# A change to a kernel

A Trainium2 kernel in raw Bass. Each change is traced through the code before it is run; then its result is given, and at the end why.

## The inputs

From the reference program:

~~~python
D_MODEL = 2048
BATCH = 1
SEQ = 256
DEPTH = 1
DEC_BATCH = 8
DEC_SEQ = 4
PAST_LEN = 2048
PAGE_SIZE = 128
D_MIX = D_MODEL
D_MLSTM = D_MIX // 2
N_HEADS = 4
HEAD_DIM = D_MLSTM // N_HEADS
D_CONV = D_MIX - D_MLSTM
CONV_WIDTH = 31
D_FF = 5632
CHUNK = 64
EPS = 1e-6
FFN_RES = 0.5
D_IN = 4 * D_MLSTM + 2 * D_CONV + 2 * N_HEADS
kernel_name = "hymba_mlstm_conformerconv_macaron_step"
_drawn_inputs = setup_inputs
def setup_inputs(seed: int = 0) -> dict:
    key = jax.random.key(seed)
    ks = iter(jax.random.split(key, 40))
    nrm = lambda shape, s: jax.random.normal(next(ks), shape, jnp.float32) * s
    gain = lambda shape: 1.0 + nrm(shape, 0.05)
    Lr = DEPTH
    b_f = jnp.broadcast_to(jnp.linspace(3.0, 6.0, N_HEADS, dtype=jnp.float32), (Lr, N_HEADS)) + nrm((Lr, N_HEADS), 0.01)
    return {
        "x_prompt": nrm((BATCH, SEQ, D_MODEL), 1.0),
        "x_sample": nrm((DEC_BATCH, DEC_SEQ, D_MODEL), 1.0),
        "state_mlstm_C": nrm((Lr, DEC_BATCH, N_HEADS, HEAD_DIM, HEAD_DIM), 0.1),
        "state_mlstm_n": nrm((Lr, DEC_BATCH, N_HEADS, HEAD_DIM), 0.1),
        "state_mlstm_m": nrm((Lr, DEC_BATCH, N_HEADS), 1.0),
        "state_conv": nrm((Lr, DEC_BATCH, CONV_WIDTH - 1, D_CONV), 0.5),
        "g_ffn1_pre": gain((Lr, D_MODEL)),
        "w_ffn1_gate": nrm((Lr, D_MODEL, D_FF), D_MODEL ** -0.5),
        "w_ffn1_up": nrm((Lr, D_MODEL, D_FF), D_MODEL ** -0.5),
        "w_ffn1_down": nrm((Lr, D_FF, D_MODEL), D_FF ** -0.5),
        "g_ffn1_post": gain((Lr, D_MODEL)),
        "g_mix_pre": gain((Lr, D_MODEL)),
        "w_in": nrm((Lr, D_MODEL, D_IN), D_MODEL ** -0.5),
        "b_igate": nrm((Lr, N_HEADS), 0.1),
        "b_fgate": b_f,
        "w_dw": nrm((Lr, CONV_WIDTH, D_CONV), CONV_WIDTH ** -0.5),
        "b_dw": nrm((Lr, D_CONV), 0.02),
        "g_conv_ln": gain((Lr, D_CONV)),
        "b_conv_ln": nrm((Lr, D_CONV), 0.02),
        "w_out": nrm((Lr, D_MIX, D_MODEL), D_MIX ** -0.5),
        "g_mix_post": gain((Lr, D_MODEL)),
        "g_ffn2_pre": gain((Lr, D_MODEL)),
        "w_ffn2_gate": nrm((Lr, D_MODEL, D_FF), D_MODEL ** -0.5),
        "w_ffn2_up": nrm((Lr, D_MODEL, D_FF), D_MODEL ** -0.5),
        "w_ffn2_down": nrm((Lr, D_FF, D_MODEL), D_FF ** -0.5),
        "g_ffn2_post": gain((Lr, D_MODEL)),
    }
def setup_inputs(seed=0):
    import zlib
    import numpy as np
    out = dict(_drawn_inputs(seed))
    spreads = {}
    factors = {'b_dw': 3.473, 'b_conv_ln': 7.614, 'g_ffn2_post': 3.455}
    for name, (base, spread) in spreads.items():
        noise = np.random.default_rng([zlib.crc32(name.encode()), seed]).standard_normal(out[name].shape)
        drawn = base * np.exp(spread * noise) if base else spread * noise
        out[name] = __import__('jax').numpy.asarray(drawn.astype(out[name].dtype))
    for name, factor in factors.items():
        out[name] = (out[name] * factor).astype(out[name].dtype)
    return out
~~~

## The kernel

This version passes the check below. Parts that the changes do not touch are left out, as marked.

~~~python
from contextlib import ExitStack
import concourse.bass as bass
import concourse.mybir as mybir
import numpy as np
F32 = mybir.dt.float32
F32R = mybir.dt.float32r
ALU = mybir.AluOpType
ACT = mybir.ActivationFunctionType
AX_X = mybir.AxisListType.X
P = 128
D_MODEL = 2048
D_FF = 5632
SEQ = 256
NB, NT = 8, 4
NS = NB * NT
TOK = SEQ + NS
H, DH = 4, 256
DC = DH // P
D_MLSTM = H * DH
D_CONV = D_MODEL - D_MLSTM
TAPS = 31
HIST = TAPS - 1
EPS = 1e-6
XC = D_MODEL // P
# ... lines 25 to 52 left out
GAINS = ("g_ffn1_pre", "g_ffn1_post", "g_mix_pre", "g_mix_post", "g_ffn2_pre", "g_ffn2_post")
V_TAP = len(GAINS) * XC
V_BDW = V_TAP + CC * TAPS
V_GLN = V_BDW + CC
V_BLN = V_GLN + CC
VEC = V_BLN + CC
R_BM, R_EM, R_WI, R_GK, ROWS = 0, TOK, 2 * TOK, 2 * TOK + NS, 3 * TOK + NS
PADT = 1 + SEQ + NB * (1 + NT)
UP_W = HIST + SEQ + NB * (HIST + NT)
DEC_AT = HIST + SEQ
DEC_W = HIST + NT
# ... lines 64 to 77 left out
Q_GROUP = 4
# ... lines 79 to 108 left out
        self.eng, self.sem, self.base, self.k, self.i, self.per = eng, sem, 0, 0, None, 0
# ... lines 110 to 118 left out
def hybrid_layer_kernel(nc, stream, x_in, vecs, gate_w, gate_vec, c_in, n_in, conv_in,
                        y_out, cp_out, np_out, cs_out, ns_out, m_out, conv_out):
    with ExitStack() as ctx:
        def sb(name, shape, dt=F32):
            return ctx.enter_context(nc.sbuf_tensor(name, shape, dt))
        def sem(name):
            return ctx.enter_context(nc.semaphore(name))
# ... lines 126 to 130 left out
        vec = sb("vec", [P, VEC])
# ... lines 132 to 179 left out
        vs = place("vs", [P, DH])
        wt = place("wt", [P, SEQ + P + NS])
        st = place("st", [P, SEQ + P + NS])
        col = place("col", [P, 6, H])
        qw = place("qw", [P, DC, 2, NS])
        assert arena[0] <= y_end, (arena, y_end)
        arena[0] = y_end
        gt = place("gt", [H, 5, TOK], F32, arena[0])
        vm_at = arena[0]
        gwt_at = vm_at + 4 * 5 * TOK
        gwt = place("gwt", [P, XC, GATE_M], F32, gwt_at)
        assert gwt_at + 4 * XC * GATE_M <= vm_at + 4 * NB * DH
        vm = place("vm", [P, NB, DH], F32R)
        late_kv = place("late_kv", [P, 2, 2, H * DH], F32, xl_at)
        late_c = place("late_c", [P, H, DC, DH], F32, vm_at)
        upad_at = arena[0]
        upad = place("upad", [P, 2, UP_W])
        prod_at = arena[0]
        prod = place("prod", [P, NT, NB, TAPS])
        lnb = place("lnb", [P, 7, TOK], F32, upad_at)
        assert upad_at + 4 * 7 * TOK <= arena[0]
        mask4 = place("mask4", [P, 4, NB], F32, prod_at)
        rows = place("rows", [H, R_GK], F32, prod_at)
        both = place("both", [NS + H, SEQ + P], F32, prod_at + 4 * R_GK)
        assert prod_at + 4 * (R_GK + SEQ + P) <= arena[0]
        n0 = place("n0", [P, H, DC, NB])
        nns = place("nns", [P, H, DC, NB])
        nnp = place("nnp", [P, H, DC])
        nred = place("nred", [P, DC, NB])
        ntmp = place("ntmp", [P, DC, NB])
        mask = place("mask", [P, NB])
        qwn = place("qwn", [P, DC, NS])
        cap = place("cap", [P, NS])
        turn = place("turn", [P, 2])
        sel = place("sel", [P, NS + H])
        gv = place("gv", [H, 2 + NB])
        mout = place("mout", [H, 1 + NB])
        assert arena[0] <= nc.sbuf_usable_end, (arena, nc.sbuf_usable_end)
        rowc, rowg = both[0:H, :], both[NS:NS + H, :]
        def squares(h):
            flat = prod[:, :, :, :].rearrange("p t b k -> p (t b k)") if h < H - 1 else bc[:, 0, :]
            return flat[:, 0:DC * SEQ].rearrange("p (c s) -> p c s", c=DC)
        key_squares = qkvo[:, 2, :, :].rearrange("p c t -> p (c t)")[:, 0:DC * SEQ].rearrange("p (c s) -> p c s", c=DC)
        ysum = rpost
        own = bass.AP(ident, 0, [[P, P], [Q_GROUP * NT, NB // Q_GROUP], [NS + NT, Q_GROUP], [1, NT]])
        qct = sq[:, :, :].rearrange("p a t -> p (a t)")[:, 0:DH]
# ... lines 226 to 231 stand in the diff
        gain_landed, first_landed, first_hi, first_lo = (sem("gain_landed"), sem("first_landed"), sem("first_hi"),
                                                         sem("first_lo"))
        vec_landed, small_landed = sem("vec_landed"), sem("small_landed")
        gates_landed, gates_scaled = sem("gates_landed"), sem("gates_scaled")
        sel_zero, sel_ready = sem("sel_zero"), sem("sel_ready")
        gates_part, gates_kept, gates_done, gates_read = (sem("gates_part"), sem("gates_kept"), sem("gates_done"),
                                                          sem("gates_read"))
        hi_ready = sem("hi_ready")
        lo_ready = [sem(f"lo_ready{s}") for s in range(SLOTS)]
        piece_done = sem("piece_done")
        tile_evicted = sem("tile_evicted")
        consts_ready = sem("consts_ready")
        x_hi, x_ready, x_new = sem("x_hi"), sem("x_ready"), sem("x_new")
        sq_ready, ssq_added, ssq_clear, sq_rest = sem("sq_ready"), sem("ssq_added"), sem("ssq_clear"), sem("sq_rest")
        xsq_ready, xsq_sum, t_ready = sem("xsq_ready"), sem("xsq_sum"), sem("t_ready")
        norm_sum, norm_sd = sem("norm_sum"), sem("norm_sd")
        norm_fac, norm_row, rstd_ready, rpost_ready = (sem("norm_fac"), sem("norm_row"), sem("rstd_ready"),
                                                       sem("rpost_ready"))
        y_scaled, y_new, y_pool, pool_t = sem("y_scaled"), sem("y_new"), sem("y_pool"), sem("pool_t")
        sig_ready, gated, h_f32, h_hi, h_ready = (sem("sig_ready"), sem("gated"), sem("h_f32"),
                                                  sem("h_hi"), sem("h_ready"))
        dve_chain, pool_chain = sem("dve_chain"), sem("pool_chain")
        pads_ready, gf_ready, az_ready, e_ready, ln_ready = (sem("pads_ready"), sem("gf_ready"), sem("az_ready"),
                                                             sem("e_ready"), sem("ln_ready"))
        args_ready, rows_ready, m_ready = sem("args_ready"), sem("rows_ready"), sem("m_ready")
        rows_stored, bc_landed = sem("rows_stored"), [sem(f"bc_landed{n}") for n in range(2)]
        both_zero, colT_done, col_ready = sem("both_zero"), sem("colT_done"), sem("col_ready")
        hist_landed, sigb_ready, u_ready = sem("hist_landed"), sem("sigb_ready"), sem("u_ready")
        tap_chain, red_ready, prod_ready = sem("tap_chain"), sem("red_ready"), sem("prod_ready")
        conv_done, ysum_added = sem("conv_done"), sem("ysum_added")
        w_exp, w_ready, wz_ready, mask_ready = sem("w_exp"), sem("w_ready"), sem("wz_ready"), sem("mask_ready")
        tr_done, dec_hi, dec_lo, vm_ready, tr_evicted = (sem("tr_done"), sem("dec_hi"), sem("dec_lo"),
                                                         sem("vm_ready"), sem("tr_evicted"))
        kv4_ready = sem("kv4_ready")
        qw_ready, den_ready = sem("qw_ready"), sem("den_ready")
        qc_done, qc_evicted, cu_done, cu_evicted = (sem("qc_done"), sem("qc_evicted"), sem("cu_done"),
                                                    sem("cu_evicted"))
        sc_done, st_ready, num_done, rden_ready, ro_ready = (sem("sc_done"), sem("st_ready"), sem("num_done"),
                                                             sem("rden_ready"), sem("ro_ready"))
        osig_ready, hm_ready, hm_hi, mix_ready, kg_ready = (
            sem("osig_ready"), sem("hm_ready"), sem("hm_hi"), sem("mix_ready"), sem("kg_ready"))
        c_landed, out_stored, small_stored = sem("c_landed"), sem("out_stored"), sem("small_stored")
        m_stored, conv_stored, cs_stored, cp_stored = (sem("m_stored"), sem("conv_stored"), sem("cs_stored"),
                                                       sem("cp_stored"))
        ln_sum, ln_cent, ln_sq, ln_pair, ln_sqsum = (sem("ln_sum"), sem("ln_cent"), sem("ln_sq"), sem("ln_pair"),
                                                     sem("ln_sqsum"))
        ln_var, ln_sd, ln_t, ln_sig, ln_silu, ln_hi, conv_ready = (
            sem("ln_var"), sem("ln_sd"), sem("ln_t"), sem("ln_sig"), sem("ln_silu"), sem("ln_hi"), sem("conv_ready"))
        out0_done = sem("out0_done")
# ... lines 281 to 286 stand in the diff
        k_turned, k_stored, late_landed = sem("k_turned"), sem("k_stored"), sem("late_landed")
        late_done, late_copied = sem("late_done"), sem("late_copied")
        block = ctx.enter_context(nc.Block())
        def gain(name, c):
            k = GAINS.index(name) * XC + c
            return vec[:, k:k + 1]
        def padded(row, k):
            if k == 0:
                return row[:, 1:1 + SEQ]
            return row[:, 1 + SEQ:PADT].rearrange("h (b t) -> h b t", b=NB)[:, :, 1:1 + NT]
        def resets(row):
            return row[:, 1 + SEQ:PADT].rearrange("h (b t) -> h b t", b=NB)[:, :, 0:1]
        def compact(row, k):
            if k == 0:
                return row[:, 0:SEQ]
            return row[:, SEQ:TOK].rearrange("h (b t) -> h b t", b=NB)
        def four(ap):
            return ap.unsqueeze(2).broadcast_to([P, DC, P // NS, NS])
        g_f, g_az, g_e, g_arg, g_wi = (gt[:, k, :] for k in range(5))
        def conv_a(h, j):
            return scr[:, j if h == 0 else 0, :]
        def conv_b(h, j):
            return scr[:, 5 + j if h == 0 else 1, :]
        def conv_sig(h, j):
            return scr[:, 2 + j if h == 0 else 2, :]
        def up_prompt(j, n, off=0):
            return upad[:, j, off:off + n]
        def up_dec(j, n, off=0):
            return upad[:, j, DEC_AT:UP_W].rearrange("p (b w) -> p b w", b=NB)[:, :, off:off + n]
        @block.sync
        def _(sp):
            def x_group(n):
                a, b = X_GROUPS[n]
                sp.dma_start(x[:, a:b, :], x_in[:, a:b, :]).then_inc(x_landed[n], 16)
            sp.dma_start(vec[:, 0:XC], vecs[:, 0:XC]).then_inc(gain_landed, 16)
            sp.dma_start(raw[:, 0, 0:FIRST * P], stream[0][:, 0:FIRST * P]).then_inc(first_landed, 16)
            x_group(1)
            sp.dma_start(raw[:, 0, FIRST * P:PIECE], stream[0][:, FIRST * P:PIECE]).then_inc(landed[0], 16)
            sp.dma_start(raw[:, 1, 0:HALF], stream[1][:, 0:HALF]).then_inc(half_landed, 16)
            sp.dma_start(raw[:, 1, HALF:PIECE], stream[1][:, HALF:PIECE]).then_inc(landed[1], 16)
            x_group(2)
            sp.dma_start(raw[:, 2, :], stream[2]).then_inc(landed[2], 16)
            x_group(3)
            x_group(4)
            sp.dma_start(raw[:, 3, :], stream[3]).then_inc(landed[3], 16)
            for s in range(SLOTS):
# ... lines 333 to 335 left out
            sp.dma_start(vec[:, XC:VEC], vecs[:, XC:VEC]).then_inc(vec_landed, 16)
# ... lines 337 to 368 left out
        def _(pe):
# ... lines 370 to 453 left out
            def post_norm(stage, banks):
# ... lines 455 to 463 left out
                for b in banks:
                    for c, lo in enumerate(BLOCKS):
                        mm = pe.transpose(bank[b][:, lo:lo + P], nfac[:, c:c + 1].broadcast_to([P, P]), ident[:, :])
# ... lines 467 to 512 left out
            def gate_parts():
# ... lines 514 to 517 left out
                for r in range(XC // Q_GROUP):
                    for j in range(Q_GROUP):
                        mm = pe.matmul(bank[7][GATE_M * j:GATE_M * (j + 1), 0:TOK], gwt[:, r * Q_GROUP + j, :],
                                       x[:, r * Q_GROUP + j, :], start=r == 0, stop=r == XC // Q_GROUP - 1,
# ... lines 522 to 558 left out
            def query_memory(h):
                pe.wait_ge(c_landed, 16 * (h + 1))
                pe.wait_ge(qw_ready, h + 1)
                pe.wait_ge(tap_chain, 2 * TAPS * (h + 1))
                if h == H - 1:
                    pe.wait_ge(ln_t, CC)
                for r in range(NB // Q_GROUP):
                    for c in range(DC):
                        for j in range(Q_GROUP):
                            mm = pe.matmul(bank[4][NS * j:NS * (j + 1), 0:DH], qw[:, c, r, :],
                                           C[:, r * Q_GROUP + j, c, :], start=(r + c == 0),
                                           stop=(r == NB // Q_GROUP - 1 and c == DC - 1), skip_group_check=True,
# ... lines 571 to 579 left out
            def attend(h):
# ... lines 581 to 583 left out
                if h:
                    pe.wait_ge(mix_ready, 2 * h)
# ... lines 586 to 673 left out
            for n in range(4 * early):
# ... lines 675 to 678 left out
                if j == 0:
                    piece_start(OUT_P + p, 0, None)
                    pe.wait_ge(mix_ready, early)
# ... lines 682 to 697 left out
            pe.wait_ge(mix_ready, 2 * H)
# ... lines 699 to 725 left out
        def _(act):
            def split_hi(g, per=0, i=None):
# ... lines 728 to 732 left out
                act.activation(whi[:, g % SLOTS, :], raw[:, g % SLOTS, :], ACT.Copy).then_inc(hi_ready, 1)
# ... lines 734 to 743 left out
            def early_operands(pre, post):
                act.activation(scr[:, 0, :], x[:, 0, :], ACT.Copy, scale=gain(pre, 0)).then_inc(old_first, 1)
                act.activation(y[:, 1, :], y[:, 1, :], ACT.Copy, scale=gain(post, 1)).then_inc(y_second, 1)
            def x_operands(g, pre, stage, splits):
                n_new, n_x = (XC - 2) * stage, XC * (stage + 1)
                act.wait_ge(norm_row, 2 * stage + 2)
                act.activation(rpost[:, :], bank[5][:, 0:TOK], ACT.Copy).then_inc(rpost_ready, 1)
                for c in range(1, XC):
# ... lines 752 to 754 left out
                    if c == 1:
                        act.wait_ge(x_ready, n_x + 1)
                        act.activation(x[:, 0, :], bank[6][:, 0:TOK], ACT.Copy).then_inc(x_first, 1)
# ... lines 758 to 761 left out
                    act.activation(xh[:, c, :], x[:, c, :], ACT.Copy, scale=gain(pre, c)).then_inc(x_hi, 1)
# ... lines 763 to 766 left out
            def first_operands():
# ... lines 768 to 770 left out
                def high(c):
                    group = [a <= c < b for a, b in X_GROUPS].index(True)
                    act.wait_ge(x_landed[group], 16)
                    act.activation(xh[:, c, :], x[:, c, :], ACT.Copy, scale=gain("g_ffn1_pre", c)).then_inc(x_hi, 1)
# ... lines 775 to 777 left out
                act.activation(whi[:, 0, 0:FIRST * P], raw[:, 0, 0:FIRST * P], ACT.Copy).then_inc(first_hi, 1)
# ... lines 779 to 782 left out
                act.activation(whi[:, 0, FIRST * P:PIECE], raw[:, 0, FIRST * P:PIECE], ACT.Copy).then_inc(hi_ready, 1)
                act.wait_ge(half_landed, 16)
                act.activation(whi[:, 1, 0:HALF], raw[:, 1, 0:HALF], ACT.Copy).then_inc(half_hi, 1)
                act.wait_ge(landed[1], 16)
                act.activation(whi[:, 1, HALF:PIECE], raw[:, 1, HALF:PIECE], ACT.Copy).then_inc(hi_ready, 1)
# ... lines 788 to 796 left out
            def ffn(g, T, f_from, sq_from, norm_at):
                for half, n in enumerate(FF_HALVES):
                    def gate_up(i, T, f, k, before, after):
# ... lines 800 to 808 left out
                        act.activation(hh[:, k, :], scr[:, 4, :], ACT.Copy).then_inc(h_hi, 1)
# ... lines 810 to 843 left out
            def down_body(g, T, tiles, n, per, i, half, sq_from, d0, norm_at):
                t = 0
                for p in range(per):
                    split_hi(g + p + LOOK, per, i)
                    if (p + 1) * CH >= (t + 1) * n:
                        if half == 1:
# ... lines 850 to 865 left out
                            if norm_at == 5:
                                act.activation(y[:, c, :], src, ACT.Copy, scale=gain("g_ffn2_post", c))\
                                   .then_inc(y_scaled, 1)
                            elif c == XC - 1:
                                act.activation(y[:, c, :], src, ACT.Copy).then_inc(tile_evicted, 1)
# ... lines 871 to 885 left out
            def gate_rows():
# ... lines 887 to 891 left out
                act.activation(rowg[:, SEQ:SEQ + P].rearrange("h (j i) -> h j i", i=NS),
                               g_arg[:, 0:NS].unsqueeze(1).broadcast_to([H, P // NS, NS]), ACT.Exp).then_inc(rows_ready, 1)
# ... lines 894 to 918 left out
            def spread_rows(h):
                act.dma_start(bc[:, h % 2, :], row_copy[h:h + 1, :].broadcast_to([P, ROWS])).then_inc(bc_landed[h % 2], 16)
            def head_part(h, k):
# ... lines 922 to 930 left out
                    spread_rows(0)
                    spread_rows(1)
                if k == 9:
                    if h == 0:
                        act.wait_ge(col_ready, 1)
                        act.wait_ge(wz_ready, 1)
                    else:
                        act.wait_ge(st_ready, h)
                    act.wait_ge(bc_landed[h % 2], 16 * (h // 2 + 1))
                    act.activation(wt[:, 0:SEQ], bc[:, h % 2, R_BM:R_BM + SEQ], ACT.Exp, bias=col[:, 0, h:h + 1])
                    act.activation(wt[:, SEQ:SEQ + P], bc[:, h % 2, R_BM + P:R_BM + SEQ], ACT.Exp, bias=col[:, 2, h:h + 1])
                    act.wait_ge(cap_added, h + 1)
                    act.activation(wt[:, SEQ + P:SEQ + P + NS], wt[:, SEQ + P:SEQ + P + NS], ACT.Exp,
                                   bias=col[:, 4, h:h + 1]).then_inc(w_exp, 1)
                if k == 8:
                    act.wait_ge(tile_evicted, tile_of(h, "v1") + 1)
                    for n in range(2):
                        last = act.activation(kv4[:, n, :, :].rearrange("p c (j t) -> p c j t", j=P // NS),
                                              four(qkvo[:, 1 + n, :, SEQ:TOK]), ACT.Copy)
                    last.then_inc(kv4_ready, 1)
                if k == 10:
                    act.wait_ge(tr_done, h + 1)
                    if h:
                        act.wait_ge(cu_done, NB * h)
                    act.wait_ge(turn_ready, 2)
                    if h:
                        act.wait_ge(qc_evicted, h)
                    act.activation(vs[:, :], bank[7][:, 0:DH], ACT.Copy, scale=turn[:, 1:2])
                    act.activation(v4[:, :], bank[7][:, 0:DH], ACT.Copy, scale=col[:, 5, h:h + 1])
                    act.activation(k4[:, :], bank[7][:, DH:2 * DH], ACT.Copy).then_inc(dec_hi, 1)
                if k == 10:
                    act.wait_ge(v_turned, h + 1)
                    store_squares(turned_v, h, squares(h), v_stored)
                if k == 12:
                    act.wait_ge(v_stored, 64 * (h + 1))
                    if h:
                        act.wait_ge(num_done, 3 * h)
                    for t in range(2):
                        half = turned_v[4 * t:4 * t + 4, :, :, h, :, :].rearrange("j b c i a -> (j b) c (i a)")
                        act.dma_start(vtok[:, t, :].rearrange("p (c e) -> p c e", c=DC), half).then_inc(v_landed, 16)
                if k == 19:
                    act.wait_ge(k_turned, h + 1)
                    store_squares(turned_k, h, key_squares, k_stored)
                if k in (12, 13):
                    act.wait_ge(dec_lo, h + 1)
                    act.wait_ge(mask_ready, 1)
# ... lines 977 to 982 stand in the diff
            def gate_part(h, o):
                if o in (2, 4):
                    e = o // 2 - 1
                    act.wait_ge(tile_evicted, tile_of(h, f"o{e}") + 1)
                    if h:
                        act.wait_ge(hm_ready, 2 * h)
                    elif e == 0:
                        act.wait_ge(u_ready, 3)
                    act.activation(qkvo[:, 3, e, :], scr[:, 3, :], ACT.Sigmoid).then_inc(osig_ready, 1)
                if o in ((7, 7) if h == H - 1 else (5, 7)):
                    for e in (0, 1) if h == H - 1 else ((o - 5) // 2,):
                        act.wait_ge(hm_ready, 2 * h + e + 1)
                        act.activation(mh[:, h * DC + e, :], bank[5 + e][:, 0:TOK], ACT.Copy).then_inc(hm_hi, 1)
            def ln_part(p):
                if p == MIX - 6:
                    act.wait_ge(conv_stored, 16 * H)
                    act.wait_ge(u_ready, 2 * H)
                    act.wait_ge(ln_cent, 1)
                    act.activation(lnb[:, 0:4, :], yc[:, 0:4, :], ACT.Square).then_inc(ln_sq, 1)
                    act.wait_ge(ln_cent, 2)
                    act.activation(lnb[:, 4:7, :], yc[:, 4:7, :], ACT.Square).then_inc(ln_sq, 1)
                    act.activation(scr[:, 0, :], yc[:, 7, :], ACT.Square).then_inc(ln_sq, 1)
                if p == MIX - 3:
                    act.wait_ge(ln_var, 1)
                    act.activation(scr[:, 2, :], scr[:, 1, :], ACT.Sqrt).then_inc(ln_sd, 1)
                if p in (MIX - 2, MIX - 1):
                    for c in range(4 * (p - MIX + 2), 4 * (p - MIX + 3)):
                        act.wait_ge(ln_t, c + 1)
                        out = lnb[:, c, :] if c < 7 else scr[:, 0, :]
                        act.activation(out, yc[:, c, :], ACT.Sigmoid, bias=vec[:, V_BLN + c:V_BLN + c + 1])\
                           .then_inc(ln_sig, 1)
                if p in (MIX + 1, MIX + 2):
                    n = p - MIX - 1
                    act.wait_ge(piece_done, OUT_P)
                    act.wait_ge(ln_silu, 4 * (n + 1))
                    act.activation(xh[:, 4 * n:4 * n + 4, :], yc[:, 4 * n:4 * n + 4, :], ACT.Copy).then_inc(ln_hi, 1)
            for p in range(MIX_FROM, MIX + 8):
                split_hi(HEAD_P + p + LOOK)
                if p == MIX_FROM:
                    load_table(2, ACT.Sqrt)
                    act.wait_ge(gates_part, 1)
                    act.activation(scr[:, 4, :], bank[7][:, 0:TOK], ACT.Copy).then_inc(gates_kept, 1)
                    pre_root(2)
                    load_table(7, ACT.Exp)
                if p == 9:
                    gate_logs()
                if p == 12:
# ... lines 1030 to 1032 left out
                    act.dma_start(m_out[:, 0:NT], mout[:, 0:NT]).then_inc(m_stored, 16)
                    act.dma_start(m_out[:, NT:1 + NB], mout[:, NT:1 + NB]).then_inc(m_stored, 16)
# ... lines 1035 to 1039 left out
            def out_squares(t, first, i):
                act.wait_ge(tile_evicted, at(OUT_T + t + 1, 4, i))
                act.wait_ge(ssq_added, at(SQ_BUFS + XC - 1 + t - 1, 4, i))
                if first:
                    act.wait_ge(mix_ready, 2 * H)
# ... lines 1045 to 1063 left out
            act.activation(y[:, XC - 1, :], last, ACT.Copy).then_inc(tile_evicted, 1)
# ... lines 1065 to 1071 left out
            def store_memory(h):
                act.wait_ge(late_done, h + 1)
                act.activation(late_c[:, h, :, :].rearrange("p c e -> p (c e)"), bank[LATE_BANK[h]][:, :], ACT.Copy)\
# ... lines 1075 to 1078 left out
            act.activation(rpost[:, :], bank[5][:, 0:TOK], ACT.Copy).then_inc(rpost_ready, 1)
# ... lines 1080 to 1082 left out
        def _(dve):
# ... lines 1084 to 1130 left out
            def residual(g, stage, T, post, pre):
# ... lines 1132 to 1134 left out
                dve.scalar_tensor_tensor(out=t, in0=y[:, 0, :], scalar=gain(post, 0), in1=bank[4][:, 0:TOK],
                                         op0=ALU.mult, op1=ALU.mult).then_inc(t_ready, 1)
                dve.wait_ge(t_ready, n_t + 1)
# ... lines 1138 to 1141 left out
                dve.tensor_tensor(t, t, x[:, 0, :], ALU.add).then_inc(t_ready, 1)
                dve.wait_ge(t_ready, n_t + 2)
                dve.scalar_tensor_tensor(out=xl[:, 0, :], in0=t, scalar=gain(pre, 0), in1=xh[:, 0, :].bitcast(F32),
                                         op0=ALU.mult, op1=ALU.subtract).then_inc(x_ready, 1)
                for m, c in enumerate(range(2, XC)):
# ... lines 1147 to 1156 left out
                    dve.scalar_tensor_tensor(out=t, in0=y[:, c, :], scalar=gain(post, c), in1=bank[4][:, 0:TOK],
                                             op0=ALU.mult, op1=ALU.mult).then_inc(t_ready, 1)
                    dve.wait_ge(t_ready, n_t + m + 3)
# ... lines 1160 to 1165 left out
            def last_residual():
                dve.wait_ge(norm_row, 5)
                dve.wait_ge(y_scaled, LAST_GROUPS[-1][1])
                for n, (a, b) in enumerate(LAST_GROUPS):
# ... lines 1170 to 1172 left out
                    row = bank[4][:, 0:TOK].unsqueeze(1).broadcast_to([P, b - a, TOK])
# ... lines 1174 to 1285 left out
            dve.wait_ge(small_landed, 32)
# ... lines 1287 to 1315 left out
                for k in range(2):
                    last = dve.scalar_tensor_tensor(out=padded(row, k), in0=compact(g_f, k), scalar=0.0,
                                                    in1=compact(log_f, k), op0=ALU.min, op1=ALU.subtract)
            link(last)
            dve.wait_ge(tile_evicted, EARLY_T + 1)
            dve.tensor_tensor_scan(b_run, one[:, :], lfb[:, :], 0.0, ALU.mult, ALU.add)
            link(dve.tensor_tensor_scan(mrun[:, :], lfm[:, :], igp[:, :], 0.0, ALU.add, ALU.max))
            for k in range(2):
                dve.tensor_tensor(compact(rows[:, R_BM:R_BM + TOK], k), padded(b_run, k), padded(mrun, k), ALU.subtract)
            dve.wait_ge(both_zero, 1)
            dve.tensor_tensor(rowc[:, 0:SEQ], padded(igp, 0), padded(b_run, 0), ALU.subtract)
            four_dec = [H, P // NS, NB, NT]
            dve.tensor_tensor(rowc[:, SEQ:SEQ + P].rearrange("h (j b t) -> h j b t", j=P // NS, t=NT),
                              padded(igp, 1).unsqueeze(1).broadcast_to(four_dec),
                              padded(b_run, 1).unsqueeze(1).broadcast_to(four_dec), ALU.subtract)
            link(dve.tensor_tensor(bm_dec, padded(b_run, 1), padded(mrun, 1), ALU.subtract))
            dve.tensor_tensor(g_arg[:, 0:NS].rearrange("h (b t) -> h b t", b=NB), compact(rowc, 1),
                              bm_dec[:, :, NT - 1:NT].broadcast_to([H, NB, NT]), ALU.add)
            dve.tensor_tensor(g_wi[:, 0:NS].rearrange("h (b t) -> h b t", b=NB), bm_dec,
                              m0.broadcast_to([H, NB, NT]), ALU.add).then_inc(args_ready, 1)
            dve.tensor_copy(mout[:, 0:1], mrun[:, SEQ:SEQ + 1])
            dve.tensor_copy(mout[:, 1:1 + NB].rearrange("h (b t) -> h b t", t=1),
                            padded(mrun, 1)[:, :, NT - 1:NT]).then_inc(m_ready, 1)
            dve.wait_ge(cap_ready, 1)
            dve.tensor_reduce(ntmp[:, 0, :].rearrange("p (r j) -> p r j", j=Q_GROUP), own, AX_X, ALU.add)
            link(dve.tensor_reduce(turn[:, 1:2], cap[:, :], AX_X, ALU.max))
            dve.tensor_reduce(turn[:, 0:1], ntmp[:, 0, :], AX_X, ALU.add).then_inc(turn_ready, 1)
            dve.tensor_scalar(turn[:, 1:2], turn[:, 1:2], 0.0, None, ALU.is_ge).then_inc(turn_ready, 1)
            def tap(h, j, k):
                n = 2 * TAPS * h + 2 * k + j
                w = vec[:, V_TAP + (2 * h + j) * TAPS + k:V_TAP + (2 * h + j) * TAPS + k + 1]
                acc = bank[4][:, j * SEQ:(j + 1) * SEQ]
                out = acc if k < TAPS - 1 else yc[:, 2 * h + j, 0:SEQ]
                if k == 0:
                    b = vec[:, V_BDW + 2 * h + j:V_BDW + 2 * h + j + 1]
                    ins = dve.tensor_scalar(out, up_prompt(j, SEQ), w, b, ALU.mult, ALU.add)
                else:
                    dve.wait_ge(tap_chain, n - 1)
                    ins = dve.scalar_tensor_tensor(out=out, in0=up_prompt(j, SEQ, k), scalar=w, in1=acc,
                                                   op0=ALU.mult, op1=ALU.add)
                ins.then_inc(tap_chain, 1)
            def conv_decode(h):
                dve.wait_ge(v_stored, 64 * min(h + 1, H - 1))
                for j in range(2):
                    n = 2 * h + j
                    if n:
# ... lines 1362 to 1367 stand in the diff
                    dve.tensor_reduce(y_dec, prod[:, :, :, :], AX_X, ALU.add).then_inc(red_ready, 1)
                for j in range(2):
                    n = 2 * h + j
                    dve.wait_ge(red_ready, n + 1)
                    dve.wait_ge(tap_chain, 2 * TAPS * (h + 1))
                    dve.tensor_scalar(yc[:, n, SEQ:TOK], yc[:, n, SEQ:TOK], vec[:, V_BDW + n:V_BDW + n + 1], None, ALU.add)\
                       .then_inc(conv_done, 1)
            def conv_part(h, c):
                if c == TAPS_FROM[h]:
                    dve.wait_ge(u_ready, 2 * h + 2)
                    dve.wait_ge(args_ready, 1)
                    if h:
                        dve.wait_ge(cu_evicted, NB * h)
                first = TAP_PAIRS[h] * (c - TAPS_FROM[h])
                if 0 <= first < TAPS:
                    for k in range(first, min(first + TAP_PAIRS[h], TAPS)):
                        for j in range(2):
                            tap(h, j, k)
                if h == H - 1 and c == TAPS_FROM[h] + -(-TAPS // TAP_PAIRS[h]):
                    conv_decode(h)
            def head_part(h, k):
                late = LATE[h] > 0
                if k == 7 and h == 0:
                    dve.wait_ge(colT_done, 1)
                    dve.tensor_copy(col[:, :, :].rearrange("p k h -> p (k h)"), bank[7][:, 0:6 * H])\
                       .then_inc(col_ready, 1)
                    dve.wait_ge(col_ready, 1)
                if k == 8:
                    if h == 0:
                        dve.wait_ge(rows_stored, 32)
                    else:
                        dve.wait_ge(v_stored, 64 * h)
                    dve.wait_ge(tile_evicted, tile_of(h, "v1") + 1)
                    for c in range(DC):
                        last = dve.transpose(out=squares(h)[:, c, :], in_=qkvo[:, 2, c, 0:SEQ])
                    last.then_inc(v_turned, 1)
                if k == 18:
                    dve.wait_ge(kg_ready, h + 1)
                    dve.wait_ge(kv4_ready, h + 1)
                    for c in range(DC):
                        last = dve.transpose(out=key_squares[:, c, :], in_=scr[:, 5 + c, 0:SEQ])
                    last.then_inc(k_turned, 1)
                if k == 11:
                    dve.wait_ge(dec_hi, h + 1)
                    for r in (NS, 3 * NS):
                        dve.scalar_tensor_tensor(out=v4[r:r + NS, :], in0=bank[7][r:r + NS, 0:DH],
                                                 scalar=col[r:r + NS, 5, h:h + 1], in1=v4[r:r + NS, :].bitcast(F32),
                                                 op0=ALU.mult, op1=ALU.subtract)
                    half = slice(2 * NS, P)
                    dve.tensor_tensor(k4[half, :], bank[7][half, DH:2 * DH], k4[half, :].bitcast(F32), ALU.subtract)\
                       .then_inc(dec_lo, 1)
                if k == 12:
                    dve.wait_ge(tile_evicted, tile_of(h, "q1") + 1)
                    dve.wait_ge(bc_landed[h % 2], 16 * (h // 2 + 1))
                    if h:
                        dve.wait_ge(num_done, 3 * h)
                    n, groups = Q_GROUP * NT, NB // Q_GROUP
                    w = bc[:, h % 2, R_WI:R_GK].rearrange("p (r i) -> p r i", r=groups).unsqueeze(1)
# ... lines 1426 to 1433 stand in the diff
                    link(last)
                    dve.tensor_tensor(qwn[:, 0, :], qwn[:, 0, :], qwn[:, 1, :], ALU.add).then_inc(qw_ready, 1)
                if k == 13:
                    dve.wait_ge(sc_done, h + 1)
                    dve.wait_ge(w_ready, h + 1)
                    if h:
                        dve.wait_ge(num_done, 3 * h)
                        dve.wait_ge(ro_ready, 2 * h)
                    n = SEQ + P
                    dve.tensor_tensor(st[:, 0:n], bank[7][:, 0:n], wt[:, 0:n], ALU.mult)
                    again = bank[5][:, 0:P + NS]
                    link(dve.tensor_tensor(again, bank[7][:, SEQ:n + NS], wt[:, SEQ:n + NS], ALU.mult))
                    dve.tensor_tensor(st[:, n:n + NS].rearrange("p (r j t) -> p r j t", j=Q_GROUP, t=NT),
                                      again[:, P:P + NS].rearrange("p (r j t) -> p r j t", j=Q_GROUP, t=NT),
                                      own, ALU.add).then_inc(st_ready, 1)
                    dve.tensor_tensor(scr[:, 4, P:SEQ], again[:, 0:P], st[:, P:SEQ], ALU.add)
                    dve.tensor_tensor(scr[:, 4, SEQ:TOK], again[:, P:P + NS], qwn[:, 0, :], ALU.add)\
                       .then_inc(sums_ready, 1)
                if k == (16 if late else 15):
                    dve.wait_ge(qc_done, h + 1)
                    dve.wait_ge(turn_ready, 2)
                    dve.scalar_tensor_tensor(out=qct[:, :], in0=bank[4][:, 0:DH], scalar=turn[:, 0:1], in1=vs[:, :],
                                             op0=ALU.mult, op1=ALU.add).then_inc(qc_evicted, 1)
                if k == 14 and h < H - 1:
                    conv_decode(h)
                if k == 15:
                    dve.wait_ge(num_done, 3 * h + 1)
                    den = bank[7][:, 0:TOK]
                    link(dve.scalar_tensor_tensor(out=scr[:, 4, :], in0=den, scalar=-1.0,
                                                  in1=bc[:, h % 2, R_EM:R_EM + TOK], op0=ALU.mult, op1=ALU.max))
                    dve.tensor_tensor(scr[:, 4, :], den, scr[:, 4, :], ALU.max).then_inc(den_ready, 1)
                    dve.wait_ge(den_ready, h + 1)
                    dve.reciprocal(scr[:, 4, :], scr[:, 4, :]).then_inc(rden_ready, 1)
                first = k - 16 - LATE[h]
                for b in ((0, 1, 2), (3, 4), (5, 6, 7))[first] if 0 <= first < 3 else ():
                    dve.wait_ge(cu_done, NB * h + b + 1)
                    src = bank[4 if b % 2 else 7][:, :]
                    Cb = C[:, b, :, :].rearrange("p c e -> p (c e)")
                    g_st = bc[:, h % 2, R_WI + b * NT + NT - 1:R_WI + (b + 1) * NT]
                    dve.scalar_tensor_tensor(out=Cb, in0=Cb, scalar=g_st, in1=src, op0=ALU.mult,
                                             op1=ALU.add).then_inc(cu_evicted, 1)
                if k == (22 if late else 19):
                    new_normaliser(h)
            def new_normaliser(h):
                dve.wait_ge(kg_ready, h + 1)
                dve.tensor_reduce(nnp[:, h, :], scr[:, 5:7, 0:SEQ], AX_X, ALU.add)
                g_st = bc[:, h % 2, R_WI:R_GK].rearrange("p (b t) -> p b t", b=NB)[:, :, NT - 1:NT]
                for c in range(DC):
                    dve.tensor_tensor(ntmp[:, c, :], n0[:, h, c, :], g_st.rearrange("p b t -> p (b t)"), ALU.mult)
# ... lines 1483 to 1485 left out
            def gate_part(h, o):
# ... lines 1487 to 1493 left out
                if o in ((7,) if late else (6, 8)):
                    for e in (0, 1) if late else (o // 2 - 3,):
                        dve.wait_ge(hm_hi, 2 * h + e + 1)
                        dve.tensor_tensor(ml[:, h * DC + e, :], bank[5 + e][:, 0:TOK],
                                          mh[:, h * DC + e, :].bitcast(F32), ALU.subtract).then_inc(mix_ready, 1)
            def ln_part(p):
                mean = bank[4][:, 0:TOK]
                if p == MIX - 7:
                    dve.wait_ge(ln_sum, 1)
                    for n in range(2):
                        dve.scalar_tensor_tensor(out=yc[:, 4 * n:4 * n + 4, :],
                                                 in0=mean.unsqueeze(1).broadcast_to([P, 4, TOK]), scalar=-1.0 / D_CONV,
# ... lines 1506 to 1517 left out
                if p == MIX - 2:
                    dve.wait_ge(ln_sd, 1)
                    link(dve.reciprocal(mean, scr[:, 2, :]))
                    for c in range(CC):
                        dve.scalar_tensor_tensor(out=yc[:, c, :], in0=yc[:, c, :],
                                                 scalar=vec[:, V_GLN + c:V_GLN + c + 1], in1=mean,
                                                 op0=ALU.mult, op1=ALU.mult).then_inc(ln_t, 1)
                if p in (MIX - 1, MIX):
                    for c in range(4 * (p - MIX + 1), 4 * (p - MIX + 2)):
                        dve.wait_ge(ln_sig, c + 1)
                        sig = lnb[:, c, :] if c < 7 else scr[:, 0, :]
                        dve.scalar_tensor_tensor(out=yc[:, c, :], in0=yc[:, c, :],
                                                 scalar=vec[:, V_BLN + c:V_BLN + c + 1], in1=sig,
# ... lines 1531 to 1577 left out
        def _(pool):
# ... lines 1579 to 1593 left out
            def ffn(g, T, f_from, stage, k):
                for half, n in enumerate(FF_HALVES):
# ... lines 1596 to 1603 left out
                    if half == 0:
                        if stage == 0:
# ... lines 1606 to 1608 left out
                            pool.tensor_tensor(gwt[:, :, :], gwt[:, :, :], vec[:, mix_gain:mix_gain + XC].unsqueeze(2)
                                               .broadcast_to([P, XC, GATE_M]), ALU.mult).then_inc(gates_scaled, 1)
# ... lines 1611 to 1656 left out
            pool.dma_start(gv[:, :], gate_vec).then_inc(small_landed, 16)
            pool.dma_start(n0[:, :, :, :], n_in).then_inc(small_landed, 16)
# ... lines 1659 to 1668 left out
            pool.affine_select(out=mask4[:, :, :], in_=mask4[:, :, :], compare_op=ALU.is_ge, fill=0.0, base=0,
                               pattern=[[-NS, 4], [-NT, NB]], channel_multiplier=1).then_inc(pool_chain, 1)
            pool.wait_ge(pool_chain, 2)
            pool.affine_select(out=mask4[:, :, :], in_=mask4[:, :, :], compare_op=ALU.is_ge, fill=0.0, base=NT - 1,
                               pattern=[[NS, 4], [NT, NB]], channel_multiplier=-1).then_inc(pads_ready, 1)
            pool.memset(both[:, :], 0.0).then_inc(both_zero, 1)
            pool.memset(ysum[:, :], 0.0)
            turns = cap[:, :].rearrange("p (r j t) -> p r j t", j=Q_GROUP, t=NT)
            pool.memset(cap[:, :], 0.0).then_inc(pool_chain, 1)
            pool.wait_ge(pool_chain, 3)
            for n, (cm, step) in enumerate(((1, 0), (-1, 1))):
                for r in range(NB // Q_GROUP):
                    for lo, hi, at0 in ((0, 3, NS), (3, 4, 12 - (NS + NT) * 3)):
                        last = pool.affine_select(out=turns[:, r, lo:hi, :], in_=turns[:, r, lo:hi, :],
                                                  compare_op=ALU.is_ge, fill=-3.0e38,
                                                  base=-cm * (at0 + Q_GROUP * NT * r + (NS + NT) * lo),
                                                  pattern=[[-cm * (NS + NT), hi - lo], [step, NT]], channel_multiplier=cm)
# ... lines 1686 to 1690 left out
            def conv_part(h, c):
                for j in ((0, 1) if c == 11 else ()) if h == 0 else {7 if h == 1 else 5: (0,), 9: (1,)}.get(c, ()):
# ... lines 1693 to 1699 left out
                    pool.tensor_tensor(up_dec(j, NT, HIST), a[:, SEQ:TOK].rearrange("p (b t) -> p b t", b=NB),
                                       sig[:, SEQ:TOK].rearrange("p (b t) -> p b t", b=NB), ALU.mult)\
                        .then_inc(u_ready, 1)
                if c == (KEYS_AT[h] + 15 - CONV_AT[h] if h < H - 1 else TAPS_FROM[h] + -(-TAPS // TAP_PAIRS[h]) + 1):
# ... lines 1704 to 1764 left out
            for n, (a, b) in enumerate(LAST_POOL):
                row = rpost[:, :].unsqueeze(1).broadcast_to([P, b - a, TOK])
# ... lines 1767 to 1788 left out
def kernel(**inputs):
# ... lines 1790 to 1812 left out
    vecs = np.concatenate(
        [col(a[g][0]) for g in GAINS]
        + [a["w_dw"][0].T.reshape(CC, P, TAPS).transpose(1, 0, 2).reshape(P, CC * TAPS)]
# ... lines 1816 to 1835 left out
    conv_new = conv[:, HIST:].reshape(D_CONV, NB, DEC_W)[:, :, NT:]
    return (y[:SEQ].reshape(1, SEQ, D_MODEL), y[SEQ:].reshape(NB, NT, D_MODEL),
# ... lines 1838 to 1845 left out
~~~

## The check

Each version is built for the chip and then run in the instruction-level simulator with its race detector on. The run must end, and the outputs must be finite and agree with the reference within bounds. A version can fail by a data race, a semaphore race, a deadlock, NaN or inf, wrong values, a read of memory that it has not written, or a refusal by the build. The simulator fills memory that was never written with NaN and refuses most reads of bytes that still belong to an earlier tile.

## Change 1, to the kernel above

~~~diff
--- before.py
+++ after.py
@@ -226,6 +226,8 @@
         kv4 = cpr[:, :, :].rearrange("p c e -> p (c e)").rearrange("p (a c m) -> p a c m", a=2, c=DC)
         psum = ctx.enter_context(nc.psum_tensor("bank", [P, 8, 512], F32))
         bank = [psum[:, i, :] for i in range(8)]
+        n0_bank = bank[6][:, TOK:TOK + DC * NB]
+        taps_bank = bank[6][:, TOK + DC * NB:TOK + DC * (NB + TAPS)]
         landed = [sem(f"piece_landed{s}") for s in range(SLOTS)]
         x_landed = [sem(f"x_landed{n}") for n in range(len(X_GROUPS))]
         half_landed, half_hi, half_lo = sem("half_landed"), sem("half_hi"), sem("half_lo")
@@ -281,6 +283,7 @@
         old_first, y_second, x_first, x_second = (sem("old_first"), sem("y_second"), sem("x_first"),
                                                   sem("x_second"))
         nn_ready = sem("nn_ready")
+        spare_ready = sem("spare_ready")
         cap_ready, cap_added = sem("cap_ready"), sem("cap_added")
         turn_ready, sums_ready = sem("turn_ready"), sem("sums_ready")
         v_turned, v_stored, v_landed = sem("v_turned"), sem("v_stored"), sem("v_landed")
@@ -977,6 +980,15 @@
                     for b in range(4 * (k - 12), 4 * (k - 11)):
                         act.activation(vm[:, b, :], v4[:, :].bitcast(F32), ACT.Copy, scale=mask[:, b:b + 1])\
                            .then_inc(vm_ready, 1)
+                if k == 11:
+                    act.wait_ge(t_ready, XC)
+                    act.wait_ge(small_landed, 32)
+                    if h:
+                        act.wait_ge(mix_ready, 2 * h)
+                    act.activation(n0_bank, n0[:, h, :, :].rearrange("p c b -> p (c b)"), ACT.Copy).then_inc(spare_ready, 1)
+                    if h < H - 1:
+                        of_head = V_TAP + DC * h * TAPS
+                        act.activation(taps_bank, vec[:, of_head:of_head + DC * TAPS], ACT.Copy).then_inc(spare_ready, 1)
                 if k == 20 + LATE[h]:
                     act.wait_ge(cu_evicted, NB * (h + 1))
                     act.dma_start(cs_out[h], C[:, :, :, :]).then_inc(cs_stored, 16)
@@ -1362,6 +1374,9 @@
                         dve.wait_ge(red_ready, n)
                     windows = bass.AP(upad, j * UP_W + DEC_AT, [[2 * UP_W, P], [1, NT], [DEC_W, NB], [1, TAPS]])
                     taps = bass.AP(vec, V_TAP + n * TAPS, [[VEC, P], [0, NT], [0, NB], [1, TAPS]])
+                    if h < H - 1:
+                        dve.wait_ge(spare_ready, 2 * (h + 1))
+                        taps = taps_bank[:, j * TAPS:(j + 1) * TAPS].unsqueeze(1).unsqueeze(1).broadcast_to([P, NT, NB, TAPS])
                     dve.tensor_tensor(prod[:, :, :, :], windows, taps, ALU.mult).then_inc(prod_ready, 1)
                     dve.wait_ge(prod_ready, n + 1)
                     y_dec = yc[:, n, SEQ:TOK].rearrange("p (b t) -> p t b", t=NT)
@@ -1426,8 +1441,10 @@
                     link(dve.tensor_tensor(bass.AP(qw, 0, [[DC * groups * NS, P], [groups * NS, DC], [NS + n, groups], [1, n]]),
                                            qkvo[:, 0, :, SEQ:TOK].rearrange("p c (r i) -> p c r i", r=groups),
                                            w.broadcast_to([P, DC, groups, n]), ALU.mult))
+                    n0_of = n0_bank.rearrange("p (c b) -> p c b", c=DC)
+                    dve.wait_ge(spare_ready, 2 * h + 1)
                     for r in range(groups):
-                        old = n0[:, h, :, Q_GROUP * r:Q_GROUP * (r + 1)].unsqueeze(3).broadcast_to([P, DC, Q_GROUP, NT])
+                        old = n0_of[:, :, Q_GROUP * r:Q_GROUP * (r + 1)].unsqueeze(3).broadcast_to([P, DC, Q_GROUP, NT])
                         last = dve.tensor_tensor(qwn[:, :, n * r:n * (r + 1)].rearrange("p c (b t) -> p c b t", t=NT),
                                                  qw[:, :, r, n * r:n * (r + 1)].rearrange("p c (b t) -> p c b t", t=NT),
                                                  old, ALU.mult)
~~~

### Trace

1. The hunks, in order.
 - Names `n0_bank` = `bank[6]` columns 288:304 and `taps_bank` = columns 304:366.
 - New semaphore `spare_ready`.
 - ACT at `k == 11`: waits on `t_ready`, `small_landed` and `mix_ready`, then copies `n0[:, h]` and, for h < 3, 62 tap weights into bank 6.
 - DVE `conv_decode`: for h < 3 waits `spare_ready` 2(h+1) and takes `taps` from PSUM.
 - DVE `k == 12`: waits 2h+1 and takes `old` from `n0_bank`.

2. Space and shape. TOK = 256+32 = 288, DC*NB = 16, DC*TAPS = 62, so the last column is 366, inside the bank's 512. `n0[:, h, :, :]` holds 2*8 = 16 values, and `rearrange("p (c b)")` restores the same order. `V_TAP + DC*h*TAPS` is where the old AP pointed for j = 0, since n = 2h+j and DC = 2. Slice `j*TAPS:(j+1)*TAPS` gives n's 31 weights. Broadcasting [P,1,1,31] to [P,4,8,31] equals the old zero-step pattern. Values agree.

3. Operand legality. ACT writes fp32 to PSUM, which is allowed. Each DVE `tensor_tensor` now has one PSUM input (`taps` or `old`) and one SBUF input (`windows` or `qw`); the Trainium skill's PSUM page allows at most one PSUM tensor input on VectorE. No Pool or DMA access touches bank 6. Nothing here is refused.

4. Semaphore counts. ACT increments twice for h = 0, 1, 2 and once for h = 3: totals 2, 4, 6, 7. DVE waits 1 then 2 at h = 0; 3 then 4 at h = 1; 5 then 6 at h = 2; 7 at h = 3. The increments come from one engine, strict FIFO, the n0 copy first each time. Value 2h+1 can mean only the n0 copy and 2h+2 only the tap copy. No wait is ambiguous or short.

5. Are the sources written before ACT reads them? `n0` comes by a Pool DMA counted in `small_landed`, and ACT waits 32, the full total of the two transfers shown. `vec` columns above XC come by `vec_landed`. The waits for that on DVE and ACT are left out, but `t_ready` at XC means stage 0's `gain("g_ffn1_post", c)` reads have been made, and those columns arrive in the same `vec[:, XC:VEC]` transfer. ACT is therefore behind that transfer by way of DVE.

6. Who held bank 6 before head 0? ACT reads `bank[6][:, 0:TOK]` as x chunk 0 in `x_operands`, and `residual` appears to use it for `t`. Per stage `t_ready` rises by 2 and then by 14 for c = 2..15, which is 16 = XC, so the wait covers stage 0's last product. DVE's last read of `t` feeds `x`, whose readiness ACT consumes before the mix. The columns also differ.

7. Reuse across heads. ACT at head h waits `mix_ready` 2h, meaning both `ml` subtractions of head h-1 have read banks 5 and 6. DVE issues them after head h-1's `k == 12` reads (followed by a `link`) and, for its taps, after `prod_ready` is waited. The DVE order of `conv_decode(h-1)` at k = 14 before `gate_part(h-1, 6..8)` follows from the numerators needed for `hm_hi`: DVE itself makes the reciprocal at k = 15. The overwrite is therefore after the reads.

8. Can the new `mix_ready` wait close a cycle? At h = 1, ACT k = 11 needs 2, which needs DVE `gate_part(0, 8)` or 7, which needs ACT `gate_part(0, 7)`. DVE then waits for ACT at k = 12. A cycle would need head 1's k = 11 or 12 to precede head 0's o = 7 or 8 in some program. The calling loops that map o and k to pieces are left out. DVE k = 13 writes `again` in bank 5 with no printed wait on `mix_ready`, so `gate_part(h-1)` e = 0 precedes it in DVE order. That supports the order of e = 0 but does not close e = 1.

9. PE against the n0 data. `attend(h)` waits `mix_ready` 2h, and numerators need `st`, published by DVE at k = 13, after the k = 12 reads. PE writes of head h into bank 6 thus follow the n0 copy and its reads. For h = 3 the tap copy is absent, and `conv_decode(3)` reads `vec` directly, which avoids bank 6.

10. PE against taps for h = 0..2. DVE reads `taps_bank` at k = 14, after `st_ready` at k = 13. Can PE be writing `bank[5 + e]` with e = 1 meanwhile? The columns 0:288 and 304:366 are disjoint, and a `start` matmul clears bits and not data, so the values survive. A simultaneous access would still be a collision in one bank and quadrant. The head's denominator goes to bank 7 first (`num_done` 3h+1). The memory part of the numerator needs `qct`, published by `qc_evicted` at DVE k = 15 or 16, after `conv_decode` in DVE order. If the numerators of bank 6 begin behind that wait, both tap reads and the tap copy are ordered ahead of them. Whether the value part starts earlier is in the left-out body of `attend`. `v_landed` alone would not order it, since `conv_decode` and the value reload both start from `v_stored` 64(h+1).

11. The tap copy itself: ACT issues it right after the n0 copy, and `conv_decode` waits for it. PE is ordered after it through the same path as in step 10.

12. Two other readers of bank 6 in the window, ACT's `mh` copy and DVE's `ml` read of head h, come after head h's numerators, and so after k = 14. The ACT copy for h+1 waits for both. These close.

13. Weighing. Values, counts, shapes and operand rules all close. Two places rest on left-out lines: bank 6 numerators against the tap read at k = 14 (a bank conflict, B), and the position of head h-1's gate against k = 11 (D). The first is the riskiest access. The line that would order it is the `qc_evicted` increment after `conv_decode`. The exclusion of the last head, whose decode convolution sits elsewhere, fits that order. The forecast is a pass, with a bank conflict as the main alternative.

Verdict before the run: it passes the check (chance of passing: 62 in 100).

### Result

The version failed with a data race.

~~~text
PsumBankConflict: PSUM bank conflict (core 0): DVE READ(bank) and the earlier Activation WRITE(bank) both use PSUM bank 6, partitions 0-31, and nothing orders them: the earlier instruction is Activation instruction #505 and engine DVE is only synchronized with Activation instructions through #504.
Prior Instruction I-9552 : ACT Activation out=[dt.float32@bank_set+3376:[[4096, 128], [1, 62]]] in=[dt.float32@vec_set+96:[[368, 128], [1, 62]], 0, 1, 0] func=ActivationFunctionType.Copy  update:S[spare_ready]++1
Current Instruction I-11645 : DVE TensorTensor wait:S[spare_ready]>=1 out=[dt.float32@qwn_90_set:[[64, 128], [32, 2], [1, 16]]] in=[dt.float32@qw_72_set:[[128, 128], [64, 2], [1, 16]], dt.float32@bank_set+3360:[[4096, 128], [8, 2], [1, 4], [0, 4]]] op=AluOpType.mult 
~~~

## Trying a fix

The message sets a DVE read of `n0_bank` (`wait:S[spare_ready]>=1`, so head 0, offset 3360) against ACT's earlier write of 62 tap weights at 3376. Both lie in bank 6, partitions 0-31; the columns differ, but the bank does not. ACT at `k == 11` issues the `n0` copy, #504, which raises `spare_ready` to 1, and then the tap copy, #505, which raises it to 2. The added line `dve.wait_ge(spare_ready, 2 * h + 1)` releases DVE at 1, while #505 may still be writing. Heads 1 and 2 repeat this with 3 and 5; head 3 has no tap copy and its 7 is right. A repair must order the `old` reads behind every copy of their head. The wait itself is the place: 2, 4, 6 and 7.

~~~diff
--- before.py
+++ after.py
@@ -1443,5 +1443,5 @@
                                            w.broadcast_to([P, DC, groups, n]), ALU.mult))
                     n0_of = n0_bank.rearrange("p (c b) -> p c b", c=DC)
-                    dve.wait_ge(spare_ready, 2 * h + 1)
+                    dve.wait_ge(spare_ready, min(2 * h + 2, 2 * H - 1))
                     for r in range(groups):
                         old = n0_of[:, :, Q_GROUP * r:Q_GROUP * (r + 1)].unsqueeze(3).broadcast_to([P, DC, Q_GROUP, NT])
~~~

Both ACT copies of a head now finish before DVE reads bank 6. ACT's tap copy has no wait after the `n0` copy, so the higher count adds no cycle, and the total of 7 matches head 3. The open risk is the one in steps 10 and 11: PE may begin its bank 6 numerators after `st_ready`, while DVE reads `taps_bank` at `k == 14`. The matmul order is left out, so a second bank conflict remains possible. Chance of passing: 64 in 100.

The patched version passed the check.

The pass confirms that ordering the `old` reads behind both copies removes the conflict, and no second one appeared; the patched version was not run on a chip. It cures the fault: the tap copy and the reads for the `qwn` products use the same bank and quadrants, so they must not overlap. "A repair must order the `old` reads behind every copy of their head" is false: the tap copy could instead be ordered behind those reads, by a wait of ACT on `qw_ready` at h + 1. That was not tried, and whether such a wait at `k == 11` would close a cycle rests on left-out lines, such as where ACT stands when the tile `q1` is evicted.

## Why change 1 failed

The rule is in the Trainium skill's PSUM page: guard by bank and quadrant, not by address. Before the change DVE took both `n0` and the tap weights from SBUF, so neither read touched a PSUM bank that ACT was filling.

A chip would be harmed if the two accesses overlap: the same page measured ScalarE write against VectorE read raising `PSUM_COLLISION`, disjoint columns included. Colliding reads mostly get wrong data, while a write that collides only with a read landed intact.

The trace in hindsight. Step 4 went wrong. It ran the counts 1 to 7 by hand and closed with "No wait is ambiguous or short", taking each value as needing to cover only the copy whose columns are read. It never asked what ACT does to bank 6 between increments 2h+1 and 2h+2, although both copies stand next to each other in the hunk.

Step 10 stated the bank rule but tested it only for PE against the taps. Step 11 looked at the tap copy against `conv_decode` and PE, never against the `k == 12` read.

Step 13 kept two other suspicions: PE numerators against the tap reads, and a cycle through `mix_ready`. The patched version keeps those accesses and waits, and the check met neither. Step 13 also repeated step 4's error when it said that the counts close. Step 6's guess that `residual` puts `t` in bank 6 was left unproved, and its remark that the columns differ is no protection within one bank and quadrant.

To carry over. When two engine writes into one PSUM bank and quadrant get separate increments, check that every access of another engine to that bank and quadrant is ordered against both of them, before or after, even when it needs only the first one's columns.
